# A change to a kernel

A Trainium2 kernel in Tile. Each change is traced through the code before it is run; then its result is given, and at the end why.

## The inputs

From the reference program:

~~~python
D_MODEL = 1024
BATCH = 1
SEQ = 512
DEPTH = 1
PLE_DIM = 256
NORM_EPS = 1e-6
DA_HEADS = 4
DA_HEAD_DIM = 64
DA_V_DIM = 2 * DA_HEAD_DIM
DA_QK = DA_HEADS * 2 * DA_HEAD_DIM
DA_WIDTH = DA_HEADS * DA_V_DIM
DA_IN_WIDTH = 2 * DA_QK + DA_WIDTH
ROPE_THETA = 500000.0
ROT_DIM = DA_HEAD_DIM // 4
Q_BLOCK = 128
RW_HEAD = 64
RW_WIDTH = D_MODEL - DA_WIDTH
RW_HEADS = RW_WIDTH // RW_HEAD
DECAY_LORA = 64
AAA_LORA = 64
GATE_LORA = 128
RW_IN_WIDTH = 3 * RW_WIDTH + DECAY_LORA + AAA_LORA + GATE_LORA
RW_GN_EPS = 64e-5
IN_WIDTH = DA_IN_WIDTH + RW_IN_WIDTH
PEER_HEADS = 8
N_KEYS = 128
N_EXPERTS = N_KEYS * N_KEYS
PEER_TOPK = 16
PEER_QDIM = 256
PEER_HALF = PEER_QDIM // 2
TOKEN_BLOCK = 128
kernel_name = "hymba_diffattn_rwkv7_peer_block"
~~~

The reference program's inputs, by name, type and shape:

~~~text
x: float32 [1, 512, 1024]
p: float32 [1, 1, 512, 256]
positions: int32 [1, 512]
norm_mix_g: float32 [1, 1024]
w_in: float32 [1, 1024, 3328]
lam_q1: float32 [1, 64]
lam_k1: float32 [1, 64]
lam_q2: float32 [1, 64]
lam_k2: float32 [1, 64]
da_subln_g: float32 [1, 128]
rw_mu: float32 [1, 1792]
rw_w0: float32 [1, 512]
rw_w_up: float32 [1, 64, 512]
rw_a0: float32 [1, 512]
rw_a_up: float32 [1, 64, 512]
rw_g_up: float32 [1, 128, 512]
rw_k_k: float32 [1, 512]
rw_k_a: float32 [1, 512]
rw_r_k: float32 [1, 8, 64]
rw_ln_g: float32 [1, 512]
rw_ln_b: float32 [1, 512]
w_out: float32 [1, 1024, 1024]
norm_ffn_g: float32 [1, 1024]
peer_w_q: float32 [1, 1024, 2048]
peer_sub_keys: float32 [1, 8, 2, 128, 128]
peer_u: float32 [1, 16384, 1024]
peer_v: float32 [1, 16384, 1024]
norm_ple_g: float32 [1, 1024]
ple_gate_w: float32 [1, 1024, 1024]
ple_proj_w: float32 [1, 256, 1024]
norm_final_g: float32 [1024]
~~~

## The kernel

This version passes the check below. Parts that the changes do not touch are left out, as marked.

~~~python
import math
from contextlib import ExitStack
import numpy as np
import concourse.bass as bass
import concourse.tile as tile
from concourse import mybir
F32 = mybir.dt.float32
F32R = mybir.dt.float32r
F16 = mybir.dt.float16
I32 = mybir.dt.int32
U32 = mybir.dt.uint32
AF = mybir.ActivationFunctionType
OP = mybir.AluOpType
AX = mybir.AxisListType
PSUM = bass.MemoryType.PSUM
T = 512
D = 1024
NB = 4
KC = 8
RW0 = 1536
LORA0 = 3072
NEG = -3.0e38
MASK = -2.0 ** 127
EPS = 1e-6
LAM_INIT = 0.8 - 0.6 * math.exp(-0.3 * 0)
# ... lines 26 to 36 stand in the diff
DA1 = (3, (0, 1))
def bcast_row(ap, n):
    return bass.AP(tensor=ap.tensor, offset=ap.offset, ap=[[0, 128], [1, n]])
def by_row(ap):
    return bass.AP(tensor=ap.tensor, offset=ap.offset, ap=[[512, 4], [2048, 32], [1, 512]])
class Kernel:
    def __init__(self, tc, a, dbg=None):
        self.tc, self.nc, self.a = tc, tc.nc, a
        self.dbg = dbg or {}
        self.flip = 0
    def debug(self, name, src, dst=None):
        if name in self.dbg:
            self.nc.sync.dma_start(self.a[name] if dst is None else dst, src)
    def setup(self, base, wp):
        nc = self.nc
        self.wp = wp
        self.ident = base.tile([128, 128], F32, name="ident")
        nc.gpsimd.memset(self.ident, 1.0)
        nc.gpsimd.affine_select(self.ident, self.ident, pattern=[[1, 128]], base=0, channel_multiplier=-1,
                                compare_op=OP.is_equal, fill=0.0)
        self.eps = base.tile([128, 1], F32, name="eps")
        nc.vector.memset(self.eps, EPS)
    def pool(self, ctx, name, bufs=1, **kw):
        if kw.get("space") != bass.MemoryType.DRAM:
            kw["reuse_waits"] = "tile"
        return ctx.enter_context(self.tc.tile_pool(name=name, bufs=bufs, **kw))
# ... lines 63 to 66 left out
    def rsqrt(self, pool, x, cols, name):
        nc = self.nc
        half = pool.tile([128, cols], F32, name=name + "h")
        nc.vector.tensor_scalar(half, x, -0.5, None, op0=OP.mult)
# ... lines 71 to 73 left out
        nc.vector.tensor_scalar(guess, bits, -1.0, float(0x5F3759DF), op0=OP.mult, op1=OP.add)
        y, t = guess.bitcast(F32), bits.bitcast(F32)
        for _ in range(3):
            nc.vector.tensor_tensor(t, y, half, op=OP.mult)
            nc.vector.tensor_tensor(t, t, y, op=OP.mult)
            nc.vector.scalar_tensor_tensor(y, t, 1.5, y, op0=OP.add, op1=OP.mult)
        return y
    def rstd(self, pool, ss, n, eps, cols=1, name="rs"):
        r = pool.tile([128, cols], F32, name=name + "m")
        self.nc.vector.tensor_scalar(r, ss, 1.0 / n, eps, op0=OP.mult, op1=OP.add)
        return self.rsqrt(pool, r, cols, name)
    def behind(self, i, first):
        self.tc.add_manual_dep(i.ins, first.ins.name, mybir.DependencyInfo(
            mybir.DependencyClass.NoSync, mybir.DependencyReason.DATA), reason="order")
    def squares(self, scr, h, ss):
        self.behind(self.nc.scalar.activation(scr, h, AF.Square, accum_out=ss), self.last_hi)
# ... lines 90 to 93 left out
    def split_later(self, hi, lo, src, eng=None, g=None):
        nc = self.nc
        eng = eng or nc.vector
        if g is not None and eng is nc.gpsimd:
            eng.tensor_scalar(src, src, g, None, op0=OP.mult)
            g = None
        self.last_hi = nc.scalar.activation(hi, src, AF.Copy, **({} if g is None else {"scale": g}))
        def rest():
            if g is None:
                self.last_lo = eng.tensor_tensor(lo, src, hi.bitcast(F32), op=OP.subtract)
            else:
                self.last_lo = eng.scalar_tensor_tensor(lo, src, g, hi.bitcast(F32), op0=OP.mult, op1=OP.subtract)
# ... lines 106 to 108 left out
    def transpose_split(self, psum, xn, hi, lo, t0=0, k_to=0, tag="tp"):
        nc = self.nc
        nk = xn.shape[1] // 128
        for k0 in range(0, nk, 4):
# ... lines 113 to 116 left out
            d = slice(k_to + k0, k_to + k0 + kn)
            self.split(hi[:, d, t0:t0 + 128], lo[:, d, t0:t0 + 128], ps[:, :kn, :])
    def fetch(self, src, pattern=None):
        raw = self.wp.tile([128, D], F32, name="wraw", tag="raw", bufs=3)
        n = 1
        for x in src.shape[1:]:
            n *= x
        self.nc.sync.dma_start(raw[:, :n] if len(src.shape) == 2 else
                               raw[:, :n].rearrange("p (k n) -> p k n", k=src.shape[1]), src)
        return raw[:, :n]
    def halves_of(self, n):
        whi = self.wp.tile([128, D], F32R, name="whi", tag="hi", bufs=2)
        wlo = self.wp.tile([128, D], F32R, name="wlo", tag="lo", bufs=2)
        return whi[:, :n], wlo[:, :n]
    def halves(self, raw, eng=None):
        whi, wlo = self.halves_of(raw.shape[1])
        self.split(whi, wlo, raw, eng)
        return whi, wlo
    def stream(self, w, c0, n, nk=KC, eng=None, g=None):
        for k in range(0, nk, 2):
# ... lines 137 to 139 left out
            else:
                hi, lo = self.halves_of(raw.shape[1])
            for j in range(2):
                s = slice(j * n, (j + 1) * n)
# ... lines 144 to 149 left out
    def proj_steps(self, psum, hi, lo, w, c0, n, consume, nk=KC, eng=None, g=None, among={}):
        nc = self.nc
        accs = [psum.tile([128, 512], F32, name=f"acc{b}", tag="acc", bufs=4) for b in range(NB)]
        for k, whi, wlo in self.stream(w, c0, n, nk, eng, g):
            for step in among.get(k, ()):
                step()
            for b in range(NB):
                s = slice(b * 128, b * 128 + 128)
# ... lines 158 to 166 left out
    def resident(self, pool, w, ks, eng=None, g=None):
        out = []
        for k in ks:
            raw = self.fetch(w[k * 128:(k + 1) * 128, :])
            if k < 2:
                hi, lo = self.halves_of(raw.shape[1])
# ... lines 173 to 178 left out
    def proj_block(self, psum, hi, lo, w, consume, bufs=4):
        for e in range(2):
            self.proj_parts(psum, [(hi, lo, e)], w, [lambda ps: consume(e, ps)], bufs)
    def proj_parts(self, psum, parts, w, consumers, bufs=4):
        nc = self.nc
        outs = [psum.tile([128, 512], F32, name="accr", tag="acc", bufs=bufs) for _ in parts]
        for k, (whi, wlo) in enumerate(w):
            for o, (hi, lo, e) in zip(outs, parts):
                d = slice(512 * e, 512 * e + 512)
                hk, lk = (x[k // 4][:, k % 4] if isinstance(x, list) else x[:, k] for x in (hi, lo))
# ... lines 189 to 193 left out
    def mixer_consts(self, pool):
# ... lines 195 to 204 left out
            elif keep_le == 1:
                nc.gpsimd.affine_select(t, t, pattern=[[1, 128]], base=0, channel_multiplier=-1,
                                        compare_op=OP.is_gt, fill=0.0)
            elif keep_le == 2:
                nc.gpsimd.affine_select(t, t, pattern=[[-1, 128]], base=0, channel_multiplier=1,
                                        compare_op=OP.is_gt, fill=0.0)
        self.tri_le = pool.tile([128, 128], F32, name="tri_le")
        nc.gpsimd.memset(self.tri_le, -EXPH)
        same_chunk(self.tri_le, 0)
        self.tri_lt = pool.tile([128, 128], F32, name="tri_lt")
        nc.gpsimd.memset(self.tri_lt, -EXPH)
        same_chunk(self.tri_lt, 1)
        self.tri_gt = pool.tile([128, 128], F32, name="tri_gt")
        nc.gpsimd.memset(self.tri_gt, -EXPH)
        same_chunk(self.tri_gt, 2)
        full = self.p2("mask", [128, 2, 128])
        nc.gpsimd.memset(full, 1.0)
        same_chunk(full[:, 0, :], 1)
        same_chunk(full[:, 1, :], 0)
        self.mask2 = pool.tile([128, 2, 32], F32, name="mask2")
# ... lines 225 to 230 stand in the diff
                                compare_op=OP.is_ge, fill=0.0)
        nc.gpsimd.affine_select(self.chunk_ind, self.chunk_ind, pattern=[[32, 4]], base=31, channel_multiplier=-1,
                                compare_op=OP.is_ge, fill=0.0)
        causal = self.p2("causal", [128, 128])
        nc.gpsimd.memset(causal, 0.0)
        nc.gpsimd.affine_select(causal, causal, pattern=[[-1, 128]], base=0, channel_multiplier=1,
                                compare_op=OP.is_ge, fill=MASK)
        self.causal, self.ident_r = (pool.tile([128, 2, 128], F32R, name=x) for x in ("causal_r", "ident_r"))
        for dst, src in ((self.causal, causal), (self.ident_r, self.ident)):
            both = self.p2("both", [128, 2, 128])
            for i in range(4):
                q, r = slice(64 * (i // 2), 64 * (i // 2) + 64), slice(64 * (i % 2), 64 * (i % 2) + 64)
                nc.sync.dma_start(both[q, i % 2, :], src[r, :])
            nc.gpsimd.tensor_copy(dst, both)
        self.w_up = pool.tile([65, 512], F32, name="w_up")
        nc.sync.dma_start(self.w_up[0:64, :], a["rw_w_up"])
        nc.sync.dma_start(self.w_up[64:65, :], a["rw_w0"])
        self.a_up = pool.tile([65, 512], F32, name="a_up")
        nc.sync.dma_start(self.a_up[0:64, :], a["rw_a_up"])
        nc.sync.dma_start(self.a_up[64:65, :], a["rw_a0"])
# ... lines 251 to 261 left out
    def lambdas(self, pool):
# ... lines 263 to 271 left out
        self.behind(nc.scalar.activation(e, e, AF.Exp), self.last_z)
        self.nlam = pool.tile([128, 1], F32, name="nlam")
        nc.vector.tensor_sub(self.nlam, e[:, 1:2], e[:, 0:1])
        nc.vector.tensor_scalar(self.nlam, self.nlam, -LAM_INIT, None, op0=OP.add)
    def rope_tables(self, pool, tmp):
# ... lines 277 to 287 left out
        nc.vector.tensor_tensor(ang, pf[:, :, None].to_broadcast([128, NB, 8]),
                                freq[:, None, :].to_broadcast([128, NB, 8]), op=OP.mult)
# ... lines 290 to 303 left out
        def reduce(y, name):
            q = f(name + "q")
            nc.vector.tensor_scalar(q, y, 1.0 / (2 * math.pi), MAGIC, op0=OP.mult, op1=OP.add)
            nc.vector.tensor_scalar(q, q, MAGIC, None, op0=OP.subtract)
            for c in P:
                nc.vector.scalar_tensor_tensor(y, q, -c, y, op0=OP.mult, op1=OP.add)
        def high(y, step, name):
            h = f(name)
            m = MAGIC * step
            nc.vector.tensor_scalar(h, y, m, None, op0=OP.add)
# ... lines 314 to 319 left out
        for step, nme in ((2.0 ** 20, "h2"), (2.0 ** 9, "h1")):
            h = high(x0, step, nme)
            c = parts(math.remainder(step, 2 * math.pi), 12)
            y = f(nme + "y")
            nc.vector.tensor_scalar(y, h, c[0] / step, None, op0=OP.mult)
            reduce(y, nme)
            for cc in c[1:]:
                nc.vector.scalar_tensor_tensor(y, h, cc / step, y, op0=OP.mult, op1=OP.add)
            terms.append(y)
        reduce(x0, "x0")
        for y in terms:
            nc.vector.tensor_add(x0, x0, y)
        reduce(x0, "xr")
        self.sin = pool.tile([128, NB, 8], F32, name="sin")
        self.cos = pool.tile([128, NB, 8], F32, name="cos")
        lim = 3.1415925
        nc.vector.tensor_scalar(x0, x0, lim, -lim, op0=OP.min, op1=OP.max)
        self.behind(nc.scalar.activation(self.sin.rearrange("p b j -> p (b j)"), x0, AF.Sin), self.last_z)
        w = f("xw")
        nc.vector.tensor_scalar(x0, x0, math.pi / 2, None, op0=OP.add)
        nc.vector.tensor_scalar(w, x0, math.pi, -2 * math.pi, op0=OP.is_gt, op1=OP.mult)
        nc.vector.tensor_add(x0, x0, w)
        nc.vector.tensor_scalar(x0, x0, lim, -lim, op0=OP.min, op1=OP.max)
        nc.scalar.activation(self.cos.rearrange("p b j -> p (b j)"), x0, AF.Sin)
    def p2(self, name, shape=(128, 512), dt=F32):
        return self.pages.tile(list(shape), dt, name=name, tag="p2", bufs=30)
    def p4(self, name, shape=(128, 1024), dt=F32):
        return self.pages.tile(list(shape), dt, name=name, tag="p4", bufs=13)
    def shift_group(self, rs, alloc, g0, n):
        nc = self.nc
        zs = {}
        zt = {}
        mu = self.p2("mu")
        nc.sync.dma_start(mu[:, :n], bcast_row(self.a["rw_mu"][:, g0:g0 + n], n))
        def consume(b, ps):
            zt[b] = self.p2("z")
            self.last_z = nc.scalar.activation(zt[b][:, :n], ps, AF.Copy, scale=rs[:, b:b + 1])
            if b == NB - 1:
                for x in range(NB):
                    shift(x)
        def shift(b):
            z, zp = zt[b], self.p2("zp")
            nc.sync.dma_start(zp[1:113, :n], z[0:112, :n])
            nc.sync.dma_start(zp[113:128, :n], z[112:127, :n])
            if b == 0:
                nc.vector.memset(zp[0:1, :n], 0.0)
            else:
                nc.sync.dma_start(zp[0:1, :n], zt[b - 1][127:128, :n])
            nc.gpsimd.tensor_tensor(zp[:, :n], zp[:, :n], z[:, :n], op=OP.subtract)
            nc.gpsimd.tensor_tensor(zp[:, :n], zp[:, :n], mu[:, :n], op=OP.mult)
            o = alloc()
            nc.gpsimd.tensor_tensor(o, z[:, :n], zp[:, :n], op=OP.add)
            zs[b] = o
        return zs, consume
    def rw_keys(self, ks):
        nc, sm, p2 = self.nc, self.small, self.p2
        nr = sm.tile([128, NB * 8], F32, name="knr", bufs=1)
        kks = []
        for b in range(NB):
            kk = p2("kk")
            self.behind(nc.vector.tensor_mul(kk, ks[b], self.k_k), self.last_lo)
            sq = p2("ksq")
            self.behind(nc.scalar.activation(sq, kk, AF.Square), self.last_hi)
            nc.vector.tensor_reduce(nr[:, b * 8:b * 8 + 8], sq.rearrange("p (h i) -> p h i", h=8), axis=AX.X, op=OP.add)
# ... lines 384 to 386 left out
        for b, kk in enumerate(kks):
            kk3 = kk.rearrange("p (h i) -> p h i", h=8)
            nc.vector.tensor_tensor(kk3, kk3, nr[:, b * 8:b * 8 + 8, None].to_broadcast([128, 8, 64]), op=OP.mult)
        return kks
    def rw_prepare(self, b, psum, r, k, v, kk, lx, st):
        nc = self.nc
        ident, sm, p2, p4 = self.ident, self.small, self.p2, self.p4
        st["v"] = v
        nc.sync.dma_start(by_row(self.d_v[b]), v)
        self.behind(nc.scalar.activation(lx[:, 0:64], lx[:, 0:64], AF.Tanh), self.mark)
        self.behind(nc.scalar.activation(lx[:, 128:256], lx[:, 128:256], AF.Sigmoid), self.mark)
# ... lines 398 to 404 left out
        st["lg"] = sm.tile([128, 128], F32, name="lg", bufs=NB)
        self.anchor = nc.vector.tensor_copy(st["lg"], pt[:, 2, :])
        p1 = psum.tile([128, 512], F32, name="plw", tag="mm")
        nc.tensor.matmul(p1, lw[:, 0, :], self.w_up, start=True, stop=True)
        sw = p2("sw")
        nc.scalar.activation(sw, p1, AF.Sigmoid)
        pa = psum.tile([128, 512], F32, name="pla", tag="mm")
        nc.tensor.matmul(pa, lw[:, 1, :], self.a_up, start=True, stop=True)
        aa = p2("aa")
        nc.scalar.activation(aa, pa, AF.Sigmoid)
        pc = psum.tile([128, 512], F32, name="pcum", tag="mm")
        nc.tensor.matmul(pc, self.tri_le, sw, start=True, stop=True)
        e_in, e_inv, e_ex, e_end = p2("e_in"), p2("e_inv"), p2("e_ex"), p2("e_end")
        nc.scalar.activation(e_in, pc, AF.Exp)
        nc.scalar.activation(e_inv, pc, AF.Exp, scale=-1.0)
        px = psum.tile([128, 512], F32, name="pex", tag="mm")
        nc.tensor.matmul(px, self.tri_lt, sw, start=True, stop=True)
        nc.scalar.activation(e_ex, px, AF.Exp)
        pr = psum.tile([128, 512], F32, name="prem", tag="mm")
        nc.tensor.matmul(pr, self.tri_gt, sw, start=True, stop=True)
        nc.scalar.activation(e_end, pr, AF.Exp)
# ... lines 426 to 428 left out
        st["pc"] = sm.tile([128, 4, 4], F32, name="pcc", bufs=NB)
        nc.scalar.activation(st["pc"], pp, AF.Exp)
        yield
        ka = p2("ka")
        nc.vector.scalar_tensor_tensor(ka, aa, 1.0, self.k_a, op0=OP.subtract, op1=OP.mult)
        k2 = k
        nc.vector.scalar_tensor_tensor(k2, ka, 1.0, k, op0=OP.add, op1=OP.mult)
# ... lines 436 to 439 left out
        self.anchor = nc.vector.tensor_mul(aa, aa, kk)
        yield
        be, kt = p2("be"), p2("kt")
# ... lines 443 to 447 left out
        st["bonus"] = sm.tile([128, 8], F32, name="bonus", bufs=NB)
        bh, kh = aa, k2
        nc.vector.tensor_mul(bh, aa, e_end)
        self.anchor = nc.vector.tensor_mul(kh, k2, e_end)
# ... lines 452 to 454 left out
        nc.vector.tensor_reduce(st["bonus"], bon.rearrange("p (h i) -> p h i", h=8), axis=AX.X, op=OP.add)
        art = p4("art", [128, 4, 2, 128])
        bet, ktt = p2("beT"), p2("ktT")
        st["rtT"] = p2("rtT", [128, 4, 128])
        for src, dst in ((be, bet), (al, art[:, :, 0, :]), (rt, art[:, :, 1, :]), (kt, ktt)):
            pt = psum.tile([128, 4, 128], F32, name="ptr", tag="tp")
            for m in range(4):
                nc.tensor.transpose(pt[:, m, :], src[:, m * 128:(m + 1) * 128], ident)
            if dst is bet or dst is ktt:
                nc.scalar.activation(dst, pt.rearrange("p m t -> p (m t)"), AF.Copy)
            else:
                nc.scalar.activation(dst, pt, AF.Copy)
                if src is rt:
                    self.anchor = nc.vector.tensor_copy(st["rtT"], pt)
        yield
        st["ab"] = self.diagonal(psum, bet, art, "ab")
        yield
        for c in range(4):
            ad = self.ad[b // 2]
            dst = bass.AP(tensor=ad.tensor, offset=ad.offset + (b % 2 * 32 + c * 8) * 1024,
                          ap=[[32, 32], [1024, 8], [1, 32]])
            nc.sync.dma_start(dst, st["ab"][32 * c:32 * c + 32, :, 0, :])
        ak = self.diagonal(psum, ktt, art, "ak")
        yield
        for x, dram in ((0, self.d_xg[b][:, 512:1024]), (1, self.d_yk[b])):
            pg = psum.tile([128, 8, 64], F32, name="pg", tag="mm")
            for h in range(8):
                for c in range(4):
                    q = slice(32 * c, 32 * c + 32)
                    nc.tensor.matmul(pg[q, h, :], ak[q, h, x, :], v[q, h * 64:h * 64 + 64], start=True, stop=True)
            g = p2("akv")
            nc.scalar.activation(g, pg.rearrange("p h v -> p (h v)"), AF.Copy)
            nc.sync.dma_start(dram, g)
            yield
    def corners(self):
        return [(i % 2, (i // 2 + 2 * (i % 2)) % 4) for i in range(8)]
    def diagonal(self, psum, lhs, art, name):
        nc = self.nc
        ps = [psum.tile([128, 4, 2, 32], F32, name="psA", tag="mm") for s in range(2)]
        for m in range(4):
            for s, c in self.corners():
                q, d = slice(64 * s, 64 * s + 64), slice(32 * c, 32 * c + 32)
                nc.tensor.matmul(ps[s][d, m, :, :], lhs[q, m * 128 + 32 * c:m * 128 + 32 * c + 32], art[q, m, :, d],
                                 start=True, stop=True)
        a = self.p2(name, [128, 8, 2, 32])
        for s in range(2):
            self.anchor = nc.vector.tensor_tensor(
                a[:, s:8:2, :, :], ps[s], self.mask2[:, None, :, :].to_broadcast([128, 4, 2, 32]), op=OP.mult)
# ... lines 503 to 535 stand in the diff
        nc.sync.dma_start(st["bh"], by_row(self.d_bh[b]))
        st["bk"], st["uv"] = self.p4("bk", [128, 4, 4, 64]), self.p4("uv", [128, 4, 4, 64])
        for par in range(2):
            o = 64 * par
            for dst, x in ((st["bk"][o:o + 32], self.d_bh[b]), (st["bk"][o + 32:o + 64], self.d_kh[b]),
                           (st["uv"][o + 32:o + 64], self.d_v[b])):
# ... lines 542 to 547 stand in the diff
            for h in range(4):
                d = slice((4 * q + h) * 64, (4 * q + h) * 64 + 64)
                for c in range(4):
                    o = slice(32 * c, 32 * c + 32)
                    nc.tensor.matmul(ps[o, h, :, :], tt[o, 4 * q + h, :], xg[o, :, d], start=True, stop=True)
            nc.scalar.activation(wu[:, :, 4 * q:4 * q + 4, :], ps.rearrange("p h x v -> p x h v"), AF.Copy)
        st["wu"] = wu
        for c in range(4):
            for par in range(2):
                nc.sync.dma_start(st["uv"][64 * par:64 * par + 32, c], wu[32 * c:32 * c + 32, 1, par::2, :])
        mt = self.p4("mt", [128, 4, 4, 64])
        for c in range(4):
            q = slice(32 * c, 32 * c + 32)
            pm = psum.tile([128, 4, 96], F32, name="pmt", tag="mm")
            for h in range(8):
                m, o = h // 2, slice(64 * (h % 2), 64 * (h % 2) + 64)
                nc.tensor.matmul(pm[o, m, 0:64], wu[q, 0, h, :], st["bh"][q, h * 64:h * 64 + 64],
                                 start=True, stop=True)
            for h in range(8):
                m, o = h // 2, slice(64 * (h % 2), 64 * (h % 2) + 64)
                nc.tensor.matmul(pm[o, m, 64:96], wu[q, 0, h, :], st["ab"][q, h, 1, :], start=True, stop=True)
            nc.scalar.activation(mt[:, c, :, :], pm[:, :, 0:64], AF.Copy)
            nc.vector.tensor_tensor(st["rtT"][:, :, q], pm[:, :, 64:96], st["rtT"][:, :, q], op=OP.add)
        st["mt"] = mt
        st["rp"] = st["rtT"]
    def rw_states(self, b, st, s_in, psum):
# ... lines 574 to 576 left out
        for c in range(4):
# ... lines 578 to 586 left out
            new = self.p2("state", [128, 4, 64])
            if s is None:
                nc.vector.tensor_copy(new, ps)
            else:
# ... lines 591 to 594 left out
                nc.vector.tensor_tensor(new, s, st["pc"][:, :, c, None].to_broadcast([128, 4, 64]), op=OP.mult)
                nc.vector.tensor_tensor(new, ps, new, op=OP.add)
# ... lines 597 to 599 left out
    def rw_out(self, b, st, psum, out):
        nc = self.nc
        sm = self.small
        p3 = psum.tile([128, 512], F32, name="plg", tag="mm")
        nc.tensor.matmul(p3, st["lg"], self.g_up, start=True, stop=True)
        g = self.p2("rwg")
        nc.scalar.activation(g, p3, AF.Copy)
        bv = self.p2("bv", [128, 8, 64])
        nc.gpsimd.tensor_tensor(bv, st["v"].rearrange("p (h v) -> p h v", h=8),
                                st["bonus"][:, :, None].to_broadcast([128, 8, 64]), op=OP.mult)
        bvf = bv.rearrange("p h v -> p (h v)")
        nc.gpsimd.tensor_tensor(bvf, bvf, self.ln_b, op=OP.add)
        y = self.p2("y", [128, 8, 64])
        yk = st["yk"].rearrange("p (h v) -> p h v", h=8)
        py = [psum.tile([128, 4, 64], F32, name="py", tag="mm") for par in range(2)]
        for m in range(4):
            for par, c in self.corners():
                q = slice(32 * c, 32 * c + 32)
                nc.tensor.matmul(py[par][q, m, :], st["ab"][q, 2 * m + par, 1, :], st["wu"][q, 1, 2 * m + par, :],
                                 start=(m == 0), stop=st["s"][c] is None and m == 3, skip_group_check=True)
        for m in range(4):
            for par, c in self.corners():
# ... lines 622 to 624 left out
                o, q = slice(64 * par, 64 * par + 64), slice(32 * c, 32 * c + 32)
                nc.tensor.matmul(py[par][q, m, :], st["rp"][o, m, q], s[o, m, :], start=False,
                                 stop=(m == 3), skip_group_check=True)
        for par in range(2):
            nc.vector.tensor_tensor(y[:, par:8:2, :], py[par], yk[:, par:8:2, :], op=OP.add)
        mean = sm.tile([128, 8], F32, name="mean")
        nc.vector.tensor_reduce(mean, y, axis=AX.X, op=OP.add)
        nc.vector.tensor_scalar(mean, mean, 1.0 / 64, None, op0=OP.mult)
        nc.vector.tensor_tensor(y, y, mean[:, :, None].to_broadcast([128, 8, 64]), op=OP.subtract)
        sq = self.p2("ysq", [128, 8, 64])
        nc.scalar.activation(sq, y, AF.Square)
        var = sm.tile([128, 8], F32, name="var")
        nc.vector.tensor_reduce(var, sq, axis=AX.X, op=OP.add)
        r = self.rstd(sm, var, 64, 64e-5, cols=8, name="grs")
        nc.vector.tensor_tensor(y, y, r[:, :, None].to_broadcast([128, 8, 64]), op=OP.mult)
# ... lines 640 to 643 left out
    def da_rope(self, z, b):
# ... lines 645 to 647 left out
        cos, sin = (x[:, b:b + 2, None, :].to_broadcast([128, 2, 8, 8]) for x in (self.cos, self.sin))
        m = self.p2("rope", [128, 4, 2, 8, 8])
# ... lines 650 to 655 left out
        nc.vector.tensor_tensor(t2, m[2], m[3], op=OP.add)
    def da_turn(self, b, z, zT, psum):
# ... lines 658 to 661 left out
        hi, lo = zT
        if isinstance(hi, list):
            for i in range(2):
                d = slice(b * 128, b * 128 + 128)
# ... lines 666 to 668 left out
    def da_block(self, b, qT, kT, vs, psum, out):
# ... lines 670 to 673 left out
        st = sm.tile([128, 4, 4], F32, name="sm")
        for h in range(4):
            pq = self.p4("pexp", [128, 2, 512])
            p = [pq[:, 0], pq[:, 1]]
            ps = [psum.tile([128, 512], F32, name="psS", tag="acc", bufs=4) for c in range(2)]
            for i, j in ((0, 0), (0, 1), (1, 0)):
                for c in range(2):
                    o = slice(64 * c, 64 * c + 64)
                    nc.tensor.matmul(ps[c][:, :nk], qT[i][o, h, :], kT[j][h // 2][o, h % 2, :nk],
                                     start=i + j == 0, stop=i == 1)
            for i in range(2):
                for c in range(2):
                    o = slice(64 * c, 64 * c + 64)
                    nc.tensor.matmul(ps[c][:, b * 128:nk], self.ident_r[o, i, :], self.causal[o, i, :], start=False,
                                     stop=i == 1, skip_group_check=True)
            for c in range(2):
                mx = st[:, c, h:h + 1]
                nc.vector.tensor_reduce(mx, ps[c][:, :nk], axis=AX.X, op=OP.max, negate=True)
# ... lines 692 to 696 left out
            self.anchor = nc.vector.scalar_tensor_tensor(p[0][:, :nk], p[1][:, :nk], f, p[0][:, :nk], op0=OP.mult, op1=OP.add)
# ... lines 698 to 700 left out
            if h % 2 == 0:
                ah2 = self.p4("ah", [128, 2, 4, 128])
# ... lines 703 to 706 left out
        po = psum.tile([128, 4, 128], F32, name="po", tag="acc", bufs=4)
# ... lines 708 to 714 left out
        sq = self.p2("osq", [128, 4, 128])
        nc.scalar.activation(sq, po, AF.Square)
        nc.vector.tensor_reduce(ss, sq, axis=AX.X, op=OP.add)
# ... lines 718 to 723 left out
                                           op0=OP.mult, op1=OP.mult)
    def ple_proj(self, psum):
        a = self.a
        w = [self.halves(self.fetch(a["ple_proj_w"][k * 128:(k + 1) * 128, :]), self.nc.gpsimd) for k in range(2)]
        hi, lo = (self.p4(f"p{x}", [128, 2, T], F32R) for x in ("hi", "lo"))
        raw = self.fetch(a["pT"].rearrange("(k p) t -> p k t", k=2))
        self.split(*(x.rearrange("p k t -> p (k t)") for x in (hi, lo)), raw, self.nc.gpsimd)
        yield
        for b in range(NB):
            s = slice(b * 128, b * 128 + 128)
            for e in range(2):
                def eat(ps):
                    o = self.p2("pp")
                    self.nc.scalar.activation(o, ps, AF.Copy)
                    self.nc.sync.dma_start(self.pd[b][:, 512 * e:512 * e + 512], o)
                self.proj_parts(psum, [(hi[:, :, s], lo[:, :, s], e)], w, [eat])
                yield
    def mixers(self, ocat_pool, psum):
        tc, nc, a = self.tc, self.nc, self.a
        w = a["w_in"]
# ... lines 744 to 750 stand in the diff
            cpool = self.pool(ctx, "mx_const")
            self.small = self.pool(ctx, "mx_small", 2)
            c1 = ExitStack()
            act = self.pool(c1, "mx_act", side="right")
            hi = act.tile([128, KC, T], F32R, name="uhi")
            lo = act.tile([128, KC, T], F32R, name="ulo")
            g = cpool.tile([128, KC], F32, name="g_mix")
            nc.sync.dma_start(g, a["norm_mix_gT"])
            rs = cpool.tile([128, NB], F32, name="r_mix")
            self.pages = self.pool(ctx, "mx_pages")
            ssx = cpool.tile([128, NB], F32, name="ss_mix")
            def columns(k):
                xt = self.p4("xt", [128, 2, T])
                nc.sync.dma_start(xt, a["xT"][k * 128:(k + 2) * 128, :].rearrange("(k p) t -> p k t", k=2))
                self.split(hi[:, k:k + 2], lo[:, k:k + 2], xt)
            def square(b):
                x = self.p4("xb")
                nc.sync.dma_start(x, a["x"][b * 128:b * 128 + 128, :])
                self.squares(x, x, ssx[:, b:b + 1])
            def row_scales():
                self.rms(rs, ssx)
            p2, p4 = self.p2, self.p4
# ... lines 773 to 777 left out
            for tag, c0, n in (("k", 512, 512), ("l", 1536, 256), ("r", 0, 512), ("v", 1024, 512)):
                z, consume = self.shift_group(rs, (lambda: self.small.tile([128, 256], F32, name="zsl", bufs=NB))
                                              if tag == "l" else (lambda: p2("zs")), c0, n)
# ... lines 781 to 787 left out
            zd, qT, kT, vs = {}, {}, [[p4(f"kT{x}{i}", [128, 2, T], F32R) for i in range(2)]
                                  for x in ("hi", "lo")], {}
            def eat_z(b, ps):
                if b % 2 == 0:
                    zd[b // 2] = p4("zqk", [128, 2, 512])
                nc.scalar.activation(zd[b // 2][:, b % 2], ps, AF.Copy, scale=rs[:, b:b + 1])
            def eat_v(b, ps):
                vs[b] = p2("dav")
# ... lines 796 to 798 left out
            def projections():
                for i, eat in enumerate((eat_z, eat_z, eat_v)):
# ... lines 801 to 804 left out
                    for b in range(NB) if i < 2 else ():
                        if i == 0:
                            qT[b] = [p2(f"qT{x}", [128, 4, 128], F32R) for x in ("hi", "lo")]
# ... lines 808 to 813 left out
            for b in range(NB):
                for i, _ in enumerate(self.rw_prepare(b, psum, zs["r"][b], zs["k"][b], zs["v"][b],
                                                      kk[b], zs["l"][b], sts[b])):
                    for _ in range(PACE[b]):
                        next(solve, None)
                    for _ in range(WEAVE[1 + b][i % len(WEAVE[1 + b])]):
                        next(ahead, None)
            for _ in ahead:
                pass
            c1.close()
            ocat = [ocat_pool.tile([128, D], F32, name=f"ocat{b}") for b in range(NB)]
            ocat_pool.first = [ocat_pool.tile([128, KC, 128], F32R, name=f"o{x}0") for x in ("hi", "lo")]
            post = self.pool(ctx, "mx_post", side="right")
            self.late_consts(cpool)
            def rw():
                s = None
                for b in range(NB):
                    self.rw_solved(b, sts[b], post, psum)
                    yield
                    yield from self.rw_states(b, sts[b], s, psum)
                    s = sts[b]["after"]
                    self.rw_out(b, sts[b], psum, ocat[b][:, 512:1024])
                    yield
            def da():
                for b in range(NB):
                    yield from self.da_block(b, qT[b], kT, vs, psum, ocat[b][:, 0:512])
# ... lines 840 to 846 stand in the diff
                    next(solve, None)
                next(rw, None)
                if i % DA0[0] in DA0[1]:
                    next(da, None)
            for i, _ in enumerate(rw):
                if i % PLE1[0] in PLE1[1]:
                    next(ple, None)
                if i % DA1[0] in DA1[1]:
                    next(da, None)
            for x in (da, ple):
                for _ in x:
                    pass
            return ocat
    def out_proj(self, ocat, first, h, ss, psum):
        nc, a = self.nc, self.a
        with ExitStack() as ctx:
            act = self.pool(ctx, "op_act")
            w = self.resident(act, a["w_out"], range(2), (nc.vector, nc.gpsimd))
            for b in range(NB):
                nc.sync.dma_start(h[b], a["x"][b * 128:b * 128 + 128, :])
            T_of, eats = {}, {}
            for b in range(NB):
                T_of[b] = first if b == 0 else [act.tile([128, KC, 128], F32R, name=f"o{x}{b}") for x in ("hi", "lo")]
                self.transpose_split(psum, ocat[b][:, 0:512], *T_of[b], tag="mm")
                self.transpose_split(psum, ocat[b][:, 512:1024], *T_of[b], k_to=4, tag="mm")
                if b == 1:
                    w += self.resident(act, a["w_out"], range(2, KC), (nc.vector, nc.gpsimd))
                def eat(b, e, ps):
                    d = slice(512 * e, 512 * e + 512)
                    nc.vector.tensor_tensor(h[b][:, d], ps, h[b][:, d], op=OP.add)
                    scr = act.tile([128, 512], F32, name="sqo", bufs=2)
# ... lines 878 to 883 left out
    def top16(self, tmp, src, n, vals, idx):
        nc = self.nc
        nc.vector.max(vals[:, 0:8], src)
        nc.vector.max_index(idx[:, 0:8], vals[:, 0:8], src)
        rest = tmp.tile([128, n], F32, name=f"rest{n}", bufs=2)
        nc.vector.match_replace(rest, vals[:, 0:8], src, NEG)
        nc.vector.max(vals[:, 8:16], rest)
        nc.vector.max_index(idx[:, 8:16], vals[:, 8:16], rest)
    def retrieve(self, hi, lo, pool):
# ... lines 893 to 900 left out
        with ExitStack() as ctx:
# ... lines 902 to 904 left out
            keys = qp.tile([128, 16, 128], F32, name="keys", bufs=1)
            nc.sync.dma_start(keys, a["sub_keys"])
            num = qp.tile([128, n], F16, name="num", bufs=1)
            nc.gpsimd.iota(num, pattern=[[1, n]], base=0, channel_multiplier=0,
                           allow_small_or_imprecise_dtypes=True)
            with ExitStack() as c2:
                psum = self.pool(c2, "q_psum", 4, space=PSUM)
                for cg in range(4):
                    accs = [psum.tile([128, 512], F32, name=f"accq{j}", tag="acc") for j in range(4)]
                    for k, whi, wlo in self.stream(a["peer_w_q"], cg * 512, 512, eng=nc.gpsimd if cg else nc.vector):
                        for j in range(4):
                            q = slice(j * 128, j * 128 + 128)
# ... lines 917 to 929 left out
            for b in (1, 2, 3, 0):
# ... lines 931 to 933 left out
                nc.vector.tensor_tensor(g, g, mx[:, :, None].to_broadcast([128, 8, 16]), op=OP.subtract)
                nc.scalar.activation(g, g, AF.Exp)
                sm = tmp.tile([128, 8], F32, name="gsm")
                nc.vector.tensor_reduce(sm, g, axis=AX.X, op=OP.add)
                nc.vector.reciprocal(sm, sm)
                nc.vector.tensor_tensor(g, g, sm[:, :, None].to_broadcast([128, 8, 16]), op=OP.mult)
        return ids, best
    def pick(self, b, cg, ps, tmp, num, n, runs, ids, best):
# ... lines 942 to 954 left out
        for i, ni, nj, at in runs:
            shape = [128, 2, ni, nj]
            nc.vector.tensor_tensor(cand[:, :, at:at + ni * nj].rearrange("p h (i j) -> p h i j", j=nj),
                                    sv[:, :, 0, i:i + ni, None].to_broadcast(shape),
                                    sv[:, :, 1, None, 0:nj].to_broadcast(shape), op=OP.add)
# ... lines 960 to 971 left out
        nc.vector.tensor_copy(p16, pos[:, :, :, None].to_broadcast([128, 2, 16, 2]))
        oh = tmp.tile([128, 2, 16, n], F16, name="oh1")
        for j in range(2):
            nc.vector.tensor_tensor(oh[:, j].rearrange("p k (c d) -> p k c d", d=2),
                                    num.rearrange("p (c d) -> p c d", d=2)[:, None].to_broadcast([128, 16, n // 2, 2]),
                                    p16[:, j, :, None, :].to_broadcast([128, 16, n // 2, 2]), op=OP.is_equal)
        for j in range(2):
            sel = tmp.tile([128, 16, n], F32, name="sel")
            nc.gpsimd.tensor_tensor(sel, oh[:, j], cid[:, j, None, :].to_broadcast([128, 16, n]), op=OP.mult)
            self.sels.append((ids[b][:, 2 * cg + j, :], sel))
    def sum_up(self):
        for x, sel in self.sels:
            self.nc.vector.tensor_reduce(x, sel, axis=AX.X, op=OP.add)
        self.sels = []
    def peer(self, outer, acc0, hdram, rp, hi, lo, xn0, u2, close):
# ... lines 987 to 996 left out
        with ExitStack() as ctx:
            dram = self.pool(ctx, "pe_dram", space=bass.MemoryType.DRAM)
# ... lines 999 to 1001 left out
            ahead = [dram.tile([128, NT], F32, name=f"ahead{n}") for n in range(AHEAD)]
            def fetch(tick):
                kind, c = tick
                src = a["ple_gate_w"][c * 128:(c + 1) * 128, :] if kind == "T" else a["peer_uT"][c].rearrange("p k j -> p (k j)") if kind == "H" else \
                    a["peer_v"][c * 128:c * 128 + 128, :]
                weights[tick] = self.fetch(src)
            def halves(tick, eng=nc.vector):
                kind, c = tick
                raw = weights[tick]
                weights[tick] = self.halves_of(raw.shape[1])
# ... lines 1012 to 1014 left out
            def hidden(c, psum, among=()):
                whi, wlo = weights.pop(("H", c))
                ps = psum.tile([128, NT], F32, name="phid", tag="hid")
                for k in range(KC):
                    s = slice(k * 128, k * 128 + 128)
# ... lines 1020 to 1024 left out
                if c < AHEAD:
                    g = rp.tile([128, D], F32, name="row", bufs=ROWS)[:, :NT]
                else:
                    g = cp.tile([128, NT], F32, name="gelu", bufs=3)
# ... lines 1029 to 1033 left out
            def recall(c):
                if c < AHEAD:
                    cs[c] = cp.tile([128, NT], F32, name="gelu", bufs=3)
# ... lines 1037 to 1073 left out
            for b in range(1, NB):
                s = slice((b - 1) * 128, b * 128)
                pt = ps_a.tile([128, 2, 128], F32, name="ptg", tag="g")
                for i, src in enumerate((ids[b], gate[b])):
                    nc.tensor.transpose(pt[:, i, :], src.rearrange(flat), self.ident)
                it = rp.tile([128, D], F32, name="row", bufs=ROWS)[:, :NT].bitcast(I32)
# ... lines 1080 to 1083 left out
                nc.vector.tensor_copy(ij[:, :, s, :], it[:, 1:3, :, None].to_broadcast([128, 2, 128, 2]))
                g2 = pt[:, 1, :, None].to_broadcast([128, 128, 2])
# ... lines 1086 to 1089 left out
            def gate_hot(grp, q):
# ... lines 1091 to 1093 left out
                s = slice(q * TB, q * TB + TB)
                def spread(v, n):
                    return v[:, s, None, :].to_broadcast([128, TB, n // 2, 2])
                def pairs(x):
                    return x.rearrange("p t (n d) -> p t n d", d=2)
                def count(c0, n):
                    return iot[:, c0:c0 + n].rearrange("p (n d) -> p n d", d=2)[:, None].to_broadcast([128, TB, n // 2, 2])
# ... lines 1101 to 1127 left out
            def combine(c, psum, among=()):
                vhi, vlo = weights.pop(("V", c))
                chi, clo = cs.pop(c)
                for b in range(NB - 1):
                    s = slice(b * 128, b * 128 + 128)
# ... lines 1133 to 1150 left out
            def issue(upto):
                while state["issued"] < min(upto, len(queue)):
# ... lines 1153 to 1156 left out
                    row = rp.tile([128, D], F32, name="row", bufs=ROWS)
                    nc.gpsimd.indirect_dma_start(out=row, out_offset=None, in_=a["peer_u" if kind == "U" else "peer_v"],
                                                 in_offset=bass.IndirectOffsetOnAxis(ap=idx[:, k:k + 1], axis=0))
                    rows[kind, k] = row
            def use():
# ... lines 1162 to 1170 left out
                elif kind == "V":
                    row = rows.pop((kind, k))
                    nc.vector.scalar_tensor_tensor(acc0, row, hid0[:, k:k + 1], acc0, op0=OP.mult, op1=OP.add)
                else:
                    s = slice(k * 16, k * 16 + 16)
# ... lines 1176 to 1186 left out
            with tc.manual_schedule():
# ... lines 1188 to 1197 left out
                for i in range(AHEAD, len(ticks)):
                    kind, n = ticks[i]
                    fetch((ticks + [("T", k) for k in range(3)])[i + 3])
                    if i + 3 >= len(ticks):
                        r = rp.tile([128, D], F32, name="row", bufs=ROWS)
# ... lines 1203 to 1234 left out
        return ph, [acc0] + res, outs, [list(x) for x in zip(*first_T)], g_ple, [weights["T", k] for k in range(3)]
    def tail(self, psum, h, outs, first, g, begun):
        tc, nc, a = self.tc, self.nc, self.a
        with ExitStack() as ctx:
# ... lines 1239 to 1253 left out
            hs = [first] + [[act.tile([128, KC, 128], F32R, name=f"t{x}{b}") for x in ("hi", "lo")]
                            for b in range(1, NB)]
# ... lines 1256 to 1259 left out
                w[k] = [act.tile([128, D], F32R, name=f"g{x}{k}") for x in ("hi", "lo")]
                self.split(*w[k], raws[k], eng, g=g[:, k:k + 1])
            def add(b):
                for e in range(2):
                    d = slice(512 * e, 512 * e + 512)
                    nc.vector.tensor_tensor(h[b][:, d], outs[b - 1, e], h[b][:, d], op=OP.add)
            def squares(b):
                ssb = tmp.tile([128, 1], F32, name="ss")
                nc.scalar.activation(tmp.tile([128, D], F32, name="sqs", bufs=1), h[b], AF.Square, accum_out=ssb)
                self.rms(rs[:, b:b + 1], ssb)
            def part(b, c0, n, ks, order):
                for k in ks:
                    if k == order[0]:
                        accs[b, c0] = psum.tile([128, 512], F32, name="accr", tag=next(banks))[:, :n]
                    o, d = accs[b, c0], slice(c0, c0 + n)
                    hk, lk = (x[k // 4][:, k % 4] if isinstance(x, list) else x[:, k] for x in hs[b])
# ... lines 1276 to 1278 left out
            def eat(b, c0, n, i):
                d = slice(c0, c0 + n)
                sg = tmp.tile([128, 512], F32, name="psg")[:, :n]
                last = nc.scalar.activation(sg, accs.pop((b, c0)), AF.Sigmoid, scale=rs[:, b:b + 1])
                if (b, c0 + n) == (NB - 1, D):
                    self.behind(nc.scalar.activation(tmp.tile([128, 1], F32, name="early"), self.eps, AF.Sqrt), last)
# ... lines 1285 to 1287 left out
            def finish(b, n):
                r = tmp.tile([128, 1], F32, name="ssr")
                nc.vector.tensor_reduce(r, ss[b][:, :n], axis=AX.X, op=OP.add)
# ... lines 1291 to 1294 left out
                for e in range(2):
                    d = slice(512 * e, 512 * e + 512)
# ... lines 1297 to 1303 left out
            add(1)
            weight(1)
            add(2)
            weight(2)
            weight(3)
            for b in range(1, NB):
# ... lines 1310 to 1313 left out
                if b == 1:
                    add(3)
# ... lines 1316 to 1333 left out
    def build(self):
        nc, a = self.nc, self.a
        with ExitStack() as ctx:
            base = self.pool(ctx, "base")
            self.setup(base, self.pool(ctx, "weights"))
            dram = self.pool(ctx, "dram", space=bass.MemoryType.DRAM)
            self.pd = [dram.tile([128, D], F32, name=f"pd{b}") for b in range(NB)]
# ... lines 1341 to 1343 left out
                def tile(s, *args, **kw):
                    s.pool = s.pool or self.pool(octx, "ocat", side="right")
                    return s.pool.tile(*args, **kw)
# ... lines 1347 to 1358 left out
            g = self.load_bcast(inp, "norm_ffn_g", D, bufs=1)
# ... lines 1360 to 1362 left out
            hd = [dram.tile([128, D], F32, name=f"hd{b}") for b in range(1, NB)]
            with ExitStack() as c2:
# ... lines 1365 to 1372 left out
                with ExitStack() as c3:
                    psum = self.pool(c3, "n2_ps", 2, space=PSUM)
                    for b in range(NB):
# ... lines 1376 to 1379 left out
                        for d in (slice(0, 512), slice(512, D)):
# ... lines 1381 to 1387 left out
                for src, dst in ((hi, dhi), (lo, dlo)):
                    nc.sync.dma_start(dst.bitcast(F32), src[:, :, 128:].bitcast(F32))
# ... lines 1390 to 1423 left out
def kernel(**inputs):
# ... lines 1425 to 1429 left out
    for n, v in laid.items():
        arrays[f"in_{n}_dram"] = v
        aps[n] = nc.dram_tensor(f"in_{n}_dram", v.shape, mybir.dt.from_np(v.dtype), kind="ExternalInput").ap()
# ... lines 1433 to 1437 left out
~~~

## The check

Each version is built for the chip and then run in the instruction-level simulator with its race detector on. The run must end, and the outputs must be finite and agree with the reference within bounds. A version can fail by a data race, a semaphore race, a deadlock, NaN or inf, wrong values, a read of memory that it has not written, or a refusal by the build. The simulator fills memory that was never written with NaN and refuses most reads of bytes that still belong to an earlier tile. Tile gives a tile its slot at its first write; tiles of one tag take their slots in the order in which the code first writes them, while other ready work may be reordered; a deadlock over slots is found when the kernel is built.

## Change 1, to the kernel above

~~~diff
--- before.py
+++ after.py
@@ -26,11 +26,11 @@
 EXPH = math.exp(-0.5)
 NKEY = 128
 WEAVE = (0, (1, 1, 1, 1, 1, 1, 0, 0), (1, 1, 1, 1, 1, 1, 0, 0), (1, 1, 1, 1, 1, 1, 0, 0), (1, 1, 1, 1, 1, 1, 0, 0))
-PACE = (0, 0, 2, 2)
+PACE = (0, 0, 2, 0)
 SUMJ = 3
 MARK = "r"
 DAP = 4
-STEPS = 4
+STEPS = 2
 DA0 = (1, (0,))
 PLE0 = (0, 1, 2, 3, 4, 5, 6, 7)
 PLE1 = (1, (0,))
@@ -225,6 +225,15 @@
         for c in range(4):
             q = slice(32 * c, 32 * c + 32)
             nc.gpsimd.tensor_copy(self.mask2[q], full[q, :, q])
+        self.maskx = pool.tile([128, 32], F32, name="maskx")
+        nc.gpsimd.memset(self.maskx, 0.0)
+        nc.gpsimd.tensor_scalar(self.maskx[:, 0:16], self.mask2[:, 1, 15:16].to_broadcast([128, 16]), -1.0, 1.0,
+                                op0=OP.mult, op1=OP.add)
+        zero = self.p2("zero")
+        nc.gpsimd.memset(zero, 0.0)
+        for td in self.td:
+            for i in range(2):
+                nc.sync.dma_start(td[:, 512 * i:512 * i + 512], zero)
         self.chunk_ind = pool.tile([128, 4], F32, name="chunk_ind")
         nc.gpsimd.memset(self.chunk_ind, -EXPH)
         nc.gpsimd.affine_select(self.chunk_ind, self.chunk_ind, pattern=[[-32, 4]], base=0, channel_multiplier=1,
@@ -503,33 +512,35 @@
         return a
     def rw_solve(self, half):
         nc = self.nc
-        u = self.p4("sol_u", [128, 32, 32])
-        x, pr = (self.p2(y, [128, 16, 32]) for y in ("sol_x", "sol_p"))
-        uf, xf = (y.rearrange("p s t -> p (s t)") for y in (u, x))
-        nc.gpsimd.memset(x, 0.0)
-        for par in range(2):
-            q = slice(64 * par, 64 * par + 64)
-            nc.sync.dma_start(uf[q], self.ad[half])
-            nc.gpsimd.memset(xf[q, par:512:34], 1.0)
-        nc.gpsimd.memset(uf[:, 0:1024:33], 1.0)
-        for t in range(1, 32):
-            n, m = (t + 1) // 2, t + 1
-            (self.behind if half == 1 else (lambda i, j: i))(nc.vector.tensor_tensor(pr[:, :n, :m], x[:, :n, :m],
-                                                u[:, None, :m, t].to_broadcast([128, n, m]), op=OP.mult), self.anchor)
-            nc.vector.tensor_reduce(x[:, :n, t], pr[:, :n, :m], axis=AX.X, op=OP.add)
+        u, pr = (self.p2(y, [128, 16, 16]) for y in ("sol_u", "sol_p"))
+        both = self.p2("sol_x", [128, 2, 16, 16])
+        x = both[:, 0]
+        nc.gpsimd.memset(both[:, 0], 0.0)
+        nc.gpsimd.memset(both[:, 0].rearrange("p s t -> p (s t)")[:, 0:256:17], 1.0)
+        ad, td = self.ad[half], self.td[half]
+        for k in range(2):
+            q = slice(64 * k, 64 * k + 64)
+            nc.sync.dma_start(u[q], bass.AP(tensor=ad.tensor, offset=ad.offset + k * (16 * 32 + 16),
+                                            ap=[[1024, 64], [32, 16], [1, 16]]))
+        for t in range(1, 16):
+            (self.behind if half == 0 else (lambda i, j: i))(nc.vector.tensor_tensor(pr[:, :t, :t], x[:, :t, :t], u[:, None, :t, t].to_broadcast([128, t, t]),
+                                                op=OP.mult), self.anchor)
+            nc.vector.tensor_reduce(x[:, :t, t], pr[:, :t, :t], axis=AX.X, op=OP.add)
             yield
-        td = self.td[half]
-        for par in range(2):
-            dst = bass.AP(tensor=td.tensor, offset=td.offset + 32 * par, ap=[[1024, 64], [64, 16], [1, 32]])
-            nc.sync.dma_start(dst, x[64 * par:64 * par + 64])
+        nc.vector.tensor_copy(both[:, 1].rearrange("p t s -> p s t"), x)
+        for k in range(2):
+            for i in range(2):
+                dst = bass.AP(tensor=td.tensor, offset=td.offset + k * (16 * 4096 + 16) + i * 2048,
+                              ap=[[32, 64], [4096, 16], [1, 16]])
+                nc.sync.dma_start(dst, both[64 * k:64 * k + 64, i])
     def rw_solved(self, b, st, post, psum):
         nc = self.nc
-        tt = self.p2("tt", [128, 8, 32])
+        xd = self.p2("xd", [128, 2, 8, 32])
         td = self.td[b // 2]
         for c in range(4):
-            src = bass.AP(tensor=td.tensor, offset=td.offset + (b % 2 * 32 + c * 8) * 1024,
-                          ap=[[32, 32], [1024, 8], [1, 32]])
-            nc.sync.dma_start(tt[32 * c:32 * c + 32], src)
+            src = bass.AP(tensor=td.tensor, offset=td.offset + (b % 2 * 32 + c * 8) * 32,
+                          ap=[[4096, 32], [2048, 2], [1, 256]])
+            nc.sync.dma_start(xd[32 * c:32 * c + 32].rearrange("p x h t -> p x (h t)"), src)
         xg = self.p4("xg", [128, 2, 512])
         nc.sync.dma_start(xg.rearrange("p x c -> p (x c)"), self.d_xg[b])
         st["bh"], st["yk"] = self.p2("bhr"), self.p2("ykr")
@@ -542,6 +553,19 @@
                 nc.sync.dma_start(dst.rearrange("p c m i -> p (c m) i"), bass.AP(tensor=x.tensor, offset=x.offset + o,
                                                                                  ap=[[2048, 32], [128, 16], [1, 64]]))
         nc.sync.dma_start(st["yk"], self.d_yk[b])
+        tt, g = self.p2("tt", [128, 8, 32]), self.p2("ux", [128, 8, 32])
+        pu = psum.tile([128, 8, 32], F32, name="pux", tag="mm")
+        for h in range(8):
+            for c in range(4):
+                q = slice(32 * c, 32 * c + 32)
+                nc.tensor.matmul(pu[q, h, :], st["ab"][q, h, 0, :], xd[q, 1, h, :], start=True, stop=True)
+        nc.vector.tensor_tensor(g, pu, self.maskx[:, None, :].to_broadcast([128, 8, 32]), op=OP.mult)
+        pu = psum.tile([128, 8, 32], F32, name="pux", tag="mm")
+        for h in range(8):
+            for c in range(4):
+                q = slice(32 * c, 32 * c + 32)
+                nc.tensor.matmul(pu[q, h, :], g[q, h, :], xd[q, 0, h, :], start=True, stop=True)
+        nc.vector.tensor_tensor(tt, pu, xd[:, 0], op=OP.add)
         wu = post.tile([128, 2, 8, 64], F32, name="wu", bufs=2)
         for q in range(2):
             ps = psum.tile([128, 4, 2, 64], F32, name="pwu", tag="mm")
@@ -744,7 +768,7 @@
         with ExitStack() as ctx:
             dram = self.pool(ctx, "mx_dram", space=bass.MemoryType.DRAM)
             self.ad = [dram.tile([64, 1024], F32, name=f"ad{i}") for i in range(2)]
-            self.td = [dram.tile([64, 1024], F32, name=f"td{i}") for i in range(2)]
+            self.td = [dram.tile([128, 1024], F32, name=f"td{i}") for i in range(2)]
             self.d_xg = [dram.tile([128, 1024], F32, name=f"d_xg{b}") for b in range(NB)]
             self.d_bh, self.d_kh, self.d_v, self.d_yk = ([dram.tile([128, 512], F32, name=f"d_{x}{b}") for b in range(NB)]
                                                for x in ("bh", "kh", "v", "yk"))
@@ -840,7 +864,7 @@
             for _ in solve:
                 pass
             solve, rw, da, ple = self.rw_solve(1), rw(), da(), self.ple_proj(psum)
-            for i in range(-(-31 // STEPS)):
+            for i in range(-(-15 // STEPS)):
                 if i in PLE0:
                     next(ple, None)
                 for _ in range(STEPS):
~~~

### Trace

1. Hunks in order.
 - `PACE` becomes (0,0,2,0) and `STEPS` becomes 2.
 - `mixer_consts` gains `maskx` [128,32] in the const pool, one p2 page `zero`, and DMAs that fill both `td` tensors.
 - `rw_solve` now solves 16x16 blocks: `u` moves from tag p4 to p2, `both` [128,2,16,16] replaces `x`, and `behind` applies to half 0 instead of half 1.
 - `rw_solved` reads `xd` [128,2,8,32] in place of `tt`, then uses two PSUM tiles `pux` (tag mm) and the pages `tt` and `ux`.
 - `td` grows to [128,1024].
 - The later solve loop runs `-(-15 // STEPS)` trips.

2. What solve is needed? `ad` is written with steps `[[32,32],[1024,8],[1,32]]`, so it holds U[matrix, s, t], strictly upper through index 0 of `mask2` (`is_gt`, column minus partition). The old loop computes X = I + XU. The new `u[q]` starts at k*(16*32+16) = 528k, the diagonal block (k,k), with rows 32 apart and 16 columns. 64 matrices times two blocks fill 128 partitions.

3. Loop by hand. At t=1, `pr[:, :1, :1]` = x[0,0]*u[0,1], and the reduce gives x[0,1]=u[0,1]. At t=8, rows 0..7 sum m=0..7. At t=15, rows 0..14 sum m=0..14. The dropped m=t term contributed only to the diagonal or to still-zero entries. The diagonal is set by `0:256:17`, 16 places. Each product reads only memset or earlier reduced elements of x; `pr` is read exactly where it was written. The result is the unit upper inverse of each block.

4. The store. `both[:, 1]` viewed "p t s -> p s t" receives x, so it holds the transpose; `both[:, 0]` was memset in full, so the copy reads nothing unwritten. The destination is row*4096 + i*2048 + matrix*32 + column, plus 16 rows and 16 columns for k=1. The largest index is 31*4096+2048+63*32+31 = 131071, the last of 128*1024. The two k writes and two i writes are disjoint.

5. Does the read match? `xd` starts at (b%2*32+c*8)*32, rows 4096 apart, x 2048 apart, 256 contiguous = 8 heads of 32. For b=1, c=3 the start is 56*32=1792, and 1792+255=2047 stays inside i=0. Off-diagonal blocks are never written by the solve; `zero`, [128,512] sent twice per tensor, covers all 1024 columns. The zero writes are traced in the constants, before the solve writes to the same DRAM tile, so Tile has a write-after-write edge. The Trainium skill ("DMA: Bandwidth & Descriptors") orders such DMAs only by a completion wait, which that edge supplies.

6. Mask. `mask2[:, 1, 15]` comes from the inclusive triangle, as for `tri_le`; its exact branch is left out. Partition p in a chunk is 1 for p<=15, so `maskx[:, 0:16]` = 1 for p>=16, and columns 16..31 stay 0. Were the triangle strict, p=15 would be kept too; `same_chunk(full[:, 1, :], 0)` beside `tri_le` says inclusive. The GPSIMD operands are SBUF only.

7. Algebra. The first matmul has lhsT `st["ab"][q, h, 0, :]` = U[s,t] and rhs D^T[s,s'], giving out[t,s'] = (DU)[s',t]. The mask keeps t>=16, s'<16: (X11 U12)^T. The second has lhsT g[t,s'] and rhs D[t,col], giving X11 U12 X22 at rows below 16 and columns from 16. `tt` = that + D, the full inverse with partition s and free t, as `tt[o, 4 * q + h, :]` expects. No sign or transpose is lost.

8. PSUM. `pux` is 8*32*4 = 1024 bytes, one bank. Each matmul has start and stop, so clearing bits of neighbours does no harm: the "PSUM — Partial Sum Buffer" page of the Trainium skill says only bits are cleared, not data. Row tile c writes only quadrant c, so no two row tiles meet in a bank x quadrant. All 8 heads and 4 chunks are written before the vector reads. Each vector op has one PSUM input, and all its operands start at partition 0. The second `pux` is filled from `g`, which comes after the first is read, so even a single slot would not cycle.

9. Tracing order of the generators. Half 0 starts at b=2, once the `ad` writes of b=0 and b=1 are traced. At least seven prepare yields are visible, so 14 or more of the 16 needed resumptions happen there, and `for _ in solve` drains the rest before `rw` begins. For half 1 there are 8 trips times 2 = 16 resumptions: 15 yields plus the stores. The old loop also had 8 trips, so `rw` is no further ahead, and block 2 cannot read `td[1]` sooner relative to the end of the loop than before.

10. Slots of p2, 30. In the late phase the persistent pages are v, rtT and ab at 4 each, qT 8 and dav 4: 24. The solve adds 3, and xd, bhr, ykr, tt, ux make 32. Does a wait here cycle? Half 1 steps no longer carry `behind`, and u, pr and both are already placed, so the solve can finish and release three: 29 fits. No cycle there.

11. Slots during b=2 are the harder case. Half 0 steps are now behind `self.anchor`, which belongs to prepare(2). Could prepare(2) need a page that the solve holds? Live are r, k, v, kk of b=2 and 3 (8), v, rtT, ab of 0 and 1 (6), the solve's 3, qT up to 8: 25. Adding aa and four e pages gives 30, before `be`. Lines 436 to 439 are left out; if al and rt are formed in place in kk and r, e_in and e_ex free first and be, kt fit. With separate pages it could jam. How many qT pages exist then is also hidden. The new order holds 3 pages where 2 stood before. This remains open and is the chief risk. At b=3 the solve's pages are gone or nearly so.

12. Does a NoSync edge itself cycle? The anchor is always an instruction traced earlier, and half 0 reads only `ad[0]`, which prepare(2) does not write. No direct cycle exists.

13. Sizes. `both`, `xd` and `zero` are 512 floats each, the p2 page size; `u`, `tt` and `ux` are smaller. SBUF grows by 128 bytes for `maskx`. DMA patterns have three dims at most, with partitions only in dim 0 on the SBUF side.

14. Weighing. Arithmetic, layout, initial zeros and ordering all close. The riskiest new access is the `xd` read of off-diagonal blocks, closed by `nc.sync.dma_start(td[:, 512 * i:512 * i + 512], zero)`. The remaining doubt is a slot deadlock in prepare(2), resting on left-out lines. The forecast is a pass.

Verdict before the run: it passes the check (chance of passing: 70 in 100).

### Result

The version deadlocked.

~~~text
DeadlockException: Deadlock detected!
Tile acc0_2224 (needed by I-2234, InstMatmult from kernel.py::159) is waiting for a slot of tag 'acc' of pool 'mx_psum' (bufs=4); all of that tag's slots are held by acc0_1564, acc1_1565, acc2_1566, acc3_1567.
Tile whi_2379 (needed by I-2381, InstActivation from kernel.py::100) is waiting for a slot of tag 'hi' of pool 'weights' (bufs=2); all of that tag's slots are held by whi_2230, whi_2280.
Tile ka_1834 (needed by I-1835, InstTensorScalarPtr from kernel.py::442) is waiting for a slot of tag 'p2' of pool 'mx_pages' (bufs=30); all of that tag's slots are held by aa_1786, ab_1239, ab_1620, e_end_1793, e_ex_1792, e_in_1790, e_inv_1791, kk_754, kk_759, qThi_1498, qThi_1507, qThi_1516, qThi_1525, qTlo_1499, qTlo_1508, qTlo_1517, qTlo_1526, rtT_1165, rtT_1538, sol_p_1810, sol_u_1809, sol_x_1811, zs_385, zs_393, zs_733, zs_741, zs_932, zs_940, zs_948, zs_956.
Tile wraw_2590 (needed by I-2591, InstDMACopy from kernel.py::124) is waiting for a slot of tag 'raw' of pool 'weights' (bufs=3); all of that tag's slots are held by wraw_2377, wraw_2522, wraw_2584.
If the tiles on a line above must be live at the same time, raise bufs= for their tag or give some of them another tag.
  line 1458, in kernel: with tile.TileContext(nc) as tc:
~~~

## Trying a fix

Step 11 counted these 30 `p2` holders, including `sol_u_1809`, `sol_p_1810` and `sol_x_1811`; the page refused is `ka_1834`, before `be`. Later half-0 steps stand behind `self.anchor` on `aa`, which needs `ka`, closing the cycle. The solve must finish independently, so its edge goes.

~~~diff
--- before.py
+++ after.py
@@ -524,6 +524,6 @@
                                             ap=[[1024, 64], [32, 16], [1, 16]]))
         for t in range(1, 16):
-            (self.behind if half == 0 else (lambda i, j: i))(nc.vector.tensor_tensor(pr[:, :t, :t], x[:, :t, :t], u[:, None, :t, t].to_broadcast([128, t, t]),
-                                                op=OP.mult), self.anchor)
+            nc.vector.tensor_tensor(pr[:, :t, :t], x[:, :t, :t], u[:, None, :t, t].to_broadcast([128, t, t]),
+                                    op=OP.mult)
             nc.vector.tensor_reduce(x[:, :t, t], pr[:, :t, :t], axis=AX.X, op=OP.add)
             yield
~~~

The three solve pages are placed before `ka`, and the steps then need only `ad[0]` and those pages. They can finish and store, leaving 27 pages held, so `ka` fits. The passing kernel also left half 0 unanchored. Half 1 is unchanged. The remaining risk is a later `p2` peak, such as the five pages of `rw_solved`, or a numerical fault that the deadlock hid. Neither looks likely by the counts in the printed lines. Chance of passing: 83 in 100.

The patched version passed the check.

The run confirms that half 0 needs no anchor once its three pages are placed: its steps finish and give the slots back. The patch cures the fault and keeps the 16x16 solve and the three `p2` pages. It gives up the change's ordering of half 0, so neither half is now held behind an anchor. "Needs `ka`" holds through a write after a read: the write of `ka` reads `aa`, which `tensor_mul(aa, aa, kk)` overwrites. The patched version was not run on a chip.

## Why change 1 failed

The rule, from the message: a tile gets no slot while all of its tag's slots are held. An edge that delays the user of held pages until after such a tile therefore closes a cycle when no other holder can give its slot back first. Before the change two things kept this away: `behind` applied to half 1 only, and the solve held two `p2` pages, its `sol_u` being a `p4` page, so `ka` could be the thirtieth.

On a chip. The build stops while the instructions are being ordered, so no program exists and nothing reaches a chip.

The trace in hindsight. Step 11 found the place and the exact 30 in "Adding aa and four e pages gives 30, before `be`", then went wrong with "e_in and e_ex free first and be, kt fit". It took `be` as the next page. The printed `ka = p2("ka")` stands between the `e_` pages and `be, kt = p2("be"), p2("kt")`, so reuse in place at `be, kt` would come too late. The step looked to unseen lines for a jam that the printed line gives.

Step 12 tested the `behind` edge alone and closed with "No direct cycle exists". The cycle needs the edge together with the slot wait, and the printed `self.anchor = nc.vector.tensor_mul(aa, aa, kk)` shows where the two meet. The patched version removes the edge and leaves the page count as it was, which shows that the count alone did not decide the case.

Step 14 then said that "ordering" closes, which is false for the ordering of half 0, and forecast a pass over an open count of 30 out of 30. The count of eight `qT` pages, left as possible in step 11, was right.

To carry over. When a tile moves to a fuller tag, or its user is newly ordered behind another chain, list every allocation of that chain up to each anchor that the user waits for, and count the tag's live pages at each one, including short-lived temporaries.
